# A change to a kernel

A Trainium2 kernel in Tile for eight cores. Each change is traced through the code before it is run; then its result is given, and at the end why.

## The inputs

From the reference program:

~~~python
D_MODEL = 1024
BATCH = 1
SEQ = 256
DEPTH = 2
D_PLE = 256
D_POOL = 512
D_CONV = D_MODEL - D_POOL
POOL_WINDOWS = (2, 4, 8, 16)
N_POOL_GROUPS = len(POOL_WINDOWS)
POOL_GROUP_DIM = D_POOL // N_POOL_GROUPS
CONV_WIDTH = 31
D_IN_PROJ = D_POOL + 2 * D_CONV
D_FF_DENSE = 2816
N_EXPERTS = 8
TOP_K = 2
D_FF_EXPERT = 3584
N_DENSE = (DEPTH + 1) // 2
N_MOE = DEPTH // 2
DEEPNORM_ALPHA = (2.0 * DEPTH) ** 0.25
DEEPNORM_BETA = (8.0 * DEPTH) ** -0.25
LN_EPS = 1e-5
kernel_name = "hybrid_pool_conformer_moe_deepnorm"
_drawn_inputs = setup_float32
def setup_float32(seed: int = 0) -> dict:
    key = jax.random.key(0)
    ks = iter(jax.random.split(key, 32))
    f32 = jnp.float32
    def nrm(shape, scale):
        return jax.random.normal(next(ks), shape, f32) * scale
    def gain(shape):
        return 1.0 + nrm(shape, 0.02)
    L = DEPTH
    return {
        "x": nrm((BATCH, SEQ, D_MODEL), 1.0),
        "p": nrm((DEPTH, BATCH, SEQ, D_PLE), 1.0),
        "w_in": nrm((L, D_MODEL, D_IN_PROJ), D_MODEL ** -0.5),
        "pool_w": nrm((L, N_POOL_GROUPS, POOL_GROUP_DIM, POOL_GROUP_DIM), POOL_GROUP_DIM ** -0.5),
        "pool_scale": gain((L, D_POOL)),
        "conv_w": nrm((L, CONV_WIDTH, D_CONV), CONV_WIDTH ** -0.5),
        "conv_b": nrm((L, D_CONV), 0.02),
        "conv_ln_g": gain((L, D_CONV)),
        "conv_ln_b": nrm((L, D_CONV), 0.02),
        "conv_pw": nrm((L, D_CONV, D_CONV), D_CONV ** -0.5),
        "w_out": nrm((L, D_MODEL, D_MODEL), DEEPNORM_BETA * D_MODEL ** -0.5),
        "ln1_g": gain((L, D_MODEL)),
        "ln1_b": nrm((L, D_MODEL), 0.02),
        "dense_w1": nrm((N_DENSE, D_MODEL, D_FF_DENSE), D_MODEL ** -0.5),
        "dense_w3": nrm((N_DENSE, D_MODEL, D_FF_DENSE), D_MODEL ** -0.5),
        "dense_w2": nrm((N_DENSE, D_FF_DENSE, D_MODEL), DEEPNORM_BETA * D_FF_DENSE ** -0.5),
        "router_w": nrm((N_MOE, D_MODEL, N_EXPERTS), D_MODEL ** -0.5),
        "exp_w1": nrm((N_MOE, N_EXPERTS, D_MODEL, D_FF_EXPERT), D_MODEL ** -0.5),
        "exp_w3": nrm((N_MOE, N_EXPERTS, D_MODEL, D_FF_EXPERT), D_MODEL ** -0.5),
        "exp_w2": nrm((N_MOE, N_EXPERTS, D_FF_EXPERT, D_MODEL), DEEPNORM_BETA * D_FF_EXPERT ** -0.5),
        "ln2_g": gain((L, D_MODEL)),
        "ln2_b": nrm((L, D_MODEL), 0.02),
        "ple_gate_w": nrm((L, D_MODEL, D_MODEL), D_MODEL ** -0.5),
        "ple_w": nrm((L, D_PLE, D_MODEL), DEEPNORM_BETA * D_PLE ** -0.5),
    }
def setup_float32(seed=0):
    import zlib
    import numpy as np
    out = dict(_drawn_inputs(seed))
    spreads = {}
    factors = {'pool_scale': 7.327, 'conv_b': 5.899, 'conv_ln_g': 7.109, 'conv_ln_b': 8.0}
    for name, (base, spread) in spreads.items():
        noise = np.random.default_rng([zlib.crc32(name.encode()), seed]).standard_normal(out[name].shape)
        drawn = base * np.exp(spread * noise) if base else spread * noise
        out[name] = __import__('jax').numpy.asarray(drawn.astype(out[name].dtype))
    for name, factor in factors.items():
        out[name] = (out[name] * factor).astype(out[name].dtype)
    return out
def setup_inputs():
    return {k: jnp.asarray(v).astype(jnp.bfloat16) for k, v in setup_float32(0).items()}
~~~

## The kernel

This version passes the check below. Parts that the changes do not touch are left out, as marked.

~~~python
import numpy as np
import ml_dtypes
from concourse import mybir
import concourse.bass as bass
ACT = mybir.ActivationFunctionType
OP = mybir.AluOpType
BF = mybir.dt.bfloat16
F32 = mybir.dt.float32
F32R = mybir.dt.float32r
AX = mybir.AxisListType
ALPHA = 4.0 ** 0.25
EPS = 1e-5
G = [list(range(8))]
def input_shard_spec():
    c = ("core_a", "core_b", "hbm")
    return {
        "pool_w": (None, ("core_a", "core_b"), None, "hbm"),
        "pool_scale": (None, c),
        "conv_w": (None, None, c),
        "conv_b": (None, c),
        "dense_w1": (None, None, c),
        "dense_w3": (None, None, c),
# ... lines 23 to 29 left out
    ident = np.eye(128, dtype=np.float32)
# ... lines 31 to 43 left out
def kernel(tc, ins, outs):
# ... lines 45 to 52 left out
    DEPTH = 5
    SY = mybir.DependencyInfo(mybir.DependencyClass.Sync, mybir.DependencyReason.DATA)
    def load(out, in_):
        d = nc.sync.dma_start(out=out, in_=in_)
        chain.append(d)
        return d
    def wload(out, in_):
        d = nc.sync.dma_start(out=out, in_=in_)
        if len(chain) >= DEPTH:
            tc.add_manual_dep(d.ins, chain[-DEPTH].ins.name, SY, reason="pace")
        while gates:
            tc.add_manual_dep(d.ins, gates.pop().ins.name, SY, reason="gate")
        chain.append(d)
        return d
    from contextlib import ExitStack
    with ExitStack() as es:
        cp = es.enter_context(tc.sbuf_pool(name="const", bufs=1))
        wp = es.enter_context(tc.sbuf_pool(name="wts", bufs=1))
        ap = es.enter_context(tc.sbuf_pool(name="act", bufs=1))
        a2 = es.enter_context(tc.sbuf_pool(name="act2", bufs=2))
        xp = es.enter_context(tc.sbuf_pool(name="xch", bufs=4))
        ep = es.enter_context(tc.sbuf_pool(name="exp", bufs=8))
        pp = es.enter_context(tc.psum_pool(name="ps", bufs=4))
        acc_p = es.enter_context(tc.psum_pool(name="psacc", bufs=1))
        es.enter_context(
            tc.manual_schedule(engines={mybir.EngineType.PE, mybir.EngineType.Activation, mybir.EngineType.DVE, mybir.EngineType.SP})
        )
        nc.scalar.preload_act_table(ACT.Silu)
        x_nat = xp.tile([128, 2, 1024], BF, name="x_nat", tag="X")
        xv = ins["x"][0].rearrange("(b p) c -> p b c", p=128)
        misc = cp.tile([128, 520], BF, name="misc")
        nc.scalar.dma_start(out=misc[:], in_=misc_d[:, :])
        for b in range(2):
            load(x_nat[:, b, :], xv[:, b, :])
        ident = misc[:, 0:128]
        tri = misc[:, 128:256]
        iota = misc[:, 256:512]
        iota8 = misc[:, 512:520]
        win, winp = [None] * 2, [None] * 2
        def load_vg(i, f, halves=(0, 1)):
            if 0 in halves:
                win[i] = wp.tile([128, 8, 128], BF, name="win_vg", tag="win_vg")
            src = ins["w_in"][i].rearrange("(k p) c -> p k c", p=128)
            for q in halves:
                f(win[i][:, :, 64 * q : 64 * q + 64], src[:, :, bass.ds(pid * 64 + 512 * (q + 1), 64)])
        def load_wpl(i, f):
            src = ins["w_in"][i].rearrange("(k p) c -> p k c", p=128)
            wpl = wp.tile([128, 8, 128], BF, name="win_p", tag="win_p")
            f(wpl[:], src[:, :, bass.ds((pid // 2) * 128, 128)])
            winp[i] = wpl
        load_vg(0, load)
        load_wpl(0, load)
        cw = cp.tile([31, 2, 64], BF, name="cw")
        nc.scalar.dma_start(out=cw[:], in_=ins["conv_w"].rearrange("i k c -> k i c"))
        band = cp.tile([128, 2, 256], BF, name="band")
        load(band[:], band_d[bass.ds(pid // 2, 1), :, :, :].rearrange("o p b t -> p (o b) t"))
        GBO = cp.tile([2, 2, 128], BF, name="GBO")
        for q, n in enumerate(("ln2_g", "ln2_b")):
            nc.sync.dma_start(out=GBO[q : q + 1], in_=ins[n][:, bass.ds(pid * 128, 128)].unsqueeze(0))
        vecB = cp.tile([36, 128], BF, name="vecB")
        nc.gpsimd.memset(vecB[:], 0.0)
        nc.gpsimd.dma_start(out=vecB[32:34, 0:64], in_=ins["conv_b"][:, :])
        nc.gpsimd.dma_start(out=vecB[34:36, 0:64], in_=ins["pool_scale"][:, :])
        for j, n in enumerate(("conv_ln_g", "conv_ln_b")):
            nc.gpsimd.dma_start(out=vecB[16 * j : 16 * j + 16, 64:128], in_=ins[n].rearrange("i (r c) -> (i r) c", c=64))
        vecA = cp.tile([64, 128], BF, name="vecA")
        for j, n in enumerate(("ln1_g", "ln1_b", "ln2_g", "ln2_b")):
            nc.gpsimd.dma_start(out=vecA[16 * j : 16 * j + 16, :], in_=ins[n].rearrange("i (k c) -> (i k) c", c=128))
        p_nat = cp.tile([128, 2, 2, 256], BF, name="p_nat")
        nc.gpsimd.dma_start(out=p_nat[:], in_=ins["p"][:, 0].rearrange("i (b t) c -> t i b c", t=128))
        rw8 = cp.tile([8, 128, 8], BF, name="rw8")
        nc.gpsimd.dma_start(out=rw8[:], in_=ins["router_w"][0].rearrange("(k p) e -> k p e", p=128))
        plw, WM, WC = [None] * 2, [None] * 2, [None] * 2
        def load_mix(i, rest=True):
            t = a2.tile([128, 64], BF, name="plw", tag="plw")
            wload(t[:], ins["pool_w"][i, 0])
            plw[i] = t
            t = wp.tile([128, 8, 1024], BF, name="WM", tag="WM")
            srcw = ins["w_out"][i, 0:512].rearrange("(r p) c -> p r c", p=64)
            for h in range(2):
                wload(t[0:64, 4 * h : 4 * h + 4], srcw[:, 4 * h : 4 * h + 4])
            WM[i] = t
            if rest:
                load_cpw(i)
            WC[i] = wp.tile([128, 4, 1024], BF, name="WC", tag="WC")
        def load_cpw(i):
            wload(WM[i][64:128, :, 0:512], ins["conv_pw"][i].rearrange("(r p) c -> p r c", p=64))
        def load_wc(i, h):
            srcw = ins["w_out"][i, 512:1024].rearrange("(k p) c -> p k c", p=128)
            wload(WC[i][:, 2 * h : 2 * h + 2], srcw[:, 2 * h : 2 * h + 2])
        load_mix(0)
        DN = wp.tile([128, 8704], BF, name="DN", tag="DN")
# ... lines 145 to 147 left out
        def load_dense():
            wload(dw1, ins["dense_w1"][0].rearrange("(k p) c -> p k c", p=128))
            wload(dw3, ins["dense_w3"][0].rearrange("(k p) c -> p k c", p=128))
        def load_dw2a():
            wload(dw2[:, 0:2, :], ins["dense_w2"][0, 0:256].rearrange("(k p) c -> p k c", p=128))
        def load_dw2b():
            wload(dw2[0:96, 2, :], ins["dense_w2"][0, 256:352])
        ple_w = [None] * 2
        def load_ple(i):
            g = wp.tile([128, 8, 128], BF, name="gw", tag="gw")
            w = wp.tile([128, 2, 128], BF, name="pw", tag="pw")
            wload(g[:], ins["ple_gate_w"][i].rearrange("(k p) c -> p k c", p=128)[:, :, bass.ds(pid * 128, 128)])
            wload(w[:], ins["ple_w"][i].rearrange("(k p) c -> p k c", p=128)[:, :, bass.ds(pid * 128, 128)])
            ple_w[i] = g, w
        ew = []
        pieces = [(c, j, q) for c in range(14) for j in range(3) for q in range(2)]
        def load_pieces(n):
            for _ in range(int(2 * n)):
                c, j, q = pieces.pop(0)
                if j == 0 and q == 0:
                    ew.append((
                        ep.tile([128, 8, 256], BF, name="ew1", tag="ew1"),
                        ep.tile([128, 8, 256], BF, name="ew3", tag="ew3"),
                        ep.tile([128, 2, 1024], BF, name="ew2", tag="ew2"),
                    ))
                t = ew[c][j]
                if j < 2:
                    src = ins[("exp_w1", "exp_w3")[j]][0, 0, :, c * 256 : (c + 1) * 256].rearrange("(k p) f -> p k f", p=128)
                    wload(t[:, 4 * q : 4 * q + 4], src[:, 4 * q : 4 * q + 4])
                else:
                    r = c * 256 + q * 128
                    wload(t[:, q], ins["exp_w2"][0, 0, r : r + 128, :])
        onesb = cp.tile([128, 128], BF, name="onesb")
        nc.vector.memset(onesb[:], 1.0)
        ones512 = cp.tile([128, 128], BF, name="ones512")
        nc.vector.memset(ones512[:], 1.0 / 512)
        ones1024 = cp.tile([128, 128], BF, name="ones1024")
        nc.vector.memset(ones1024[:], 1.0 / 1024)
        po = [[acc_p.tile([128, 512], F32, name=f"po{jb}{q}") for q in range(2)] for jb in range(2)]
        def warm(n, rhs=None, dst=None):
            for _ in range(n):
                if rhs is None:
                    nc.tensor.matmul(
                        (dst or po[0][0])[:].rearrange("p (a f) -> p a f", a=4), onesb[:], onesb[:].unsqueeze(1).to_broadcast([128, 4, 128]),
                        start=True, stop=True,
                    )
                else:
                    nc.tensor.matmul(
                        po[0][0][:].rearrange("p (a f) -> p a f", a=2), onesb[:], rhs.unsqueeze(1).to_broadcast([128, 2, 256]),
                        start=True, stop=True,
                    )
        warm(6)
        sls = []
        for q in range(3):
            t = cp.tile([128, 256], F32, name=f"esl{q}")
            nc.gpsimd.memset(t[:], 0.0)
            sls.append(t)
        I2 = cp.tile([128, 64], BF, name="I2")
        nc.vector.tensor_add(I2[:], ident[:, 0:64], ident[:, 64:128])
        wT = cp.tile([128, 2, 16], BF, name="wT")
        nc.vector.memset(wT[:], 0.0)
        D = []
        def build_D(i, eng):
            d = cp.tile([128, 16, 64], BF, name=f"D{i}")
            eng.tensor_tensor(
                d[:],
                I2[:].unsqueeze(1).to_broadcast([128, 16, 64]),
                wT[:, i, :].unsqueeze(2).to_broadcast([128, 16, 64]),
                OP.mult,
            )
            D.append(d)
        X = xp.tile([128, 8, 256], BF, name="X0", tag="X")
        for q in range(4):
            pt = pp.tile([128, 2, 256], BF, name="pt", tag="mm")
            for b in range(2):
                for k2 in range(2):
                    k = q * 2 + k2
                    nc.tensor.transpose(pt[:, k2, b * 128 : (b + 1) * 128], x_nat[:, b, k * 128 : (k + 1) * 128], ident)
            if q % 2 == 0:
                nc.vector.tensor_copy(X[:, 2 * q : 2 * q + 2, :], pt[:])
            else:
                nc.scalar.copy(X[:, 2 * q : 2 * q + 2, :], pt[:])
        pt = pp.tile([64, 2, 32], BF, name="ptc", tag="mm")
        for i in range(2):
            nc.tensor.transpose(pt[:, i, 0:31], cw[:, i, :], ident[0:31, 0:31])
        nc.scalar.mul(wT[0:64, :, :], pt[:].rearrange("p i (k o) -> p i k o", o=2)[:, :, :, 0], 0.5)
        nc.scalar.mul(wT[64:128, :, 0:15], pt[:, :, 0:30].rearrange("p i (k o) -> p i k o", o=2)[:, :, :, 1], 0.5)
        build_D(0, nc.vector)
        VA = cp.tile([128, 64], F32, name="VA")
        VB = cp.tile([128, 36], F32, name="VB")
        VAb = cp.tile([128, 64], BF, name="VAb")
        m01 = cp.tile([128, 2], F32, name="m01")
        pT = []
        rwf = cp.tile([128, 8, 8], F32, name="rwf")
        RW = cp.tile([1, 3, 11], F32, name="RW")
        def params_b():
            pt = pp.tile([128, 36], BF, name="ptv", tag="mm")
            nc.tensor.transpose(pt[:], vecB[:], ident[0:36, 0:36])
            nc.vector.tensor_copy(VB[:], pt[:])
        def params_a():
            pt = pp.tile([128, 64], BF, name="ptv", tag="mm")
            nc.tensor.transpose(pt[:], vecA[:], ident[0:64, 0:64])
            nc.vector.tensor_copy(VA[:], pt[:])
            nc.vector.tensor_copy(VAb[:], pt[:])
            nc.vector.tensor_copy(m01[:], ident[:, 0:2])
            params_p()
            own_tokens(X, xf0)
            load_wc(0, 0)
            load_wc(0, 1)
            load_dense()
            load_dw2b()
        def params_p():
            build_D(1, nc.gpsimd)
            for i in range(2):
                pt = pp.tile([128, 2, 256], BF, name="ptp", tag="mm")
                for k in range(2):
                    for b in range(2):
                        nc.tensor.transpose(pt[:, k, b * 128 : (b + 1) * 128], p_nat[:, i, b, k * 128 : (k + 1) * 128], ident)
                t = cp.tile([128, 2, 256], BF, name=f"pT{i}")
                nc.vector.tensor_scalar(t[:], pt[:], 0.5, None, OP.mult)
                pT.append(t)
        def params_r():
            pt = pp.tile([128, 8, 8], BF, name="ptr", tag="mm")
            for e in range(8):
                nc.tensor.transpose(pt[:, e, :], rw8[:, :, e], ident[0:8, 0:8])
            nc.vector.tensor_copy(rwf[:].rearrange("p k e -> p e k"), pt[:])
            for q in range(2):
                nc.vector.memset(po[1][q][:], 0.0)
        cgbs = []
        def params_c():
            cgb = pp.tile([1, 2, 8], F32, name="cgb", tag="mm")
            for q in range(2):
                for k in range(8):
                    c = 8 + 16 * q + k
                    nc.tensor.matmul(cgb[:, q, :], VA[:, c : c + 1], rwf[:, k, :], start=(q == 0 and k == 0), stop=(q == 1 and k == 7), skip_group_check=True)
            cgbs.append(cgb)
        def params_d():
            cgb = cgbs[0]
            nc.vector.memset(RW[:], 0.0)
            for q in range(3):
                nc.vector.memset(RW[:, q, 8 + q : 9 + q], 1.0)
            nc.vector.tensor_copy(RW[:, 0:2, 0:8], cgb[:])
            nc.vector.tensor_mul(rwf[:], rwf[:], VA[:, 8:16].unsqueeze(2).to_broadcast([128, 8, 8]))
        def coll(out, in_, **kw):
            with tc.collective(replica_groups=G, shared_outs=[out], sems=1) as cc:
                (recv,) = cc.sems
                inc = cc.remote_dma_broadcast_einops(out, in_, remote_sem=recv, **kw)
                cc.wait_inc(recv, inc, acquire=[out])
        def coll_tok(out, in_):
            with tc.collective(replica_groups=G, shared_outs=[out], sems=1) as cc:
                (recv,) = cc.sems
                inc = 0
                for b in range(2):
                    inc += cc.remote_dma_broadcast_einops(
                        out[:, b], in_[16 * b : 16 * b + 16], remote_sem=recv, repeat="R j f -> S (R j) f"
                    )
                cc.wait_inc(recv, inc, acquire=[out])
        def own_tokens(X, dst):
            v = X[:].rearrange("p k (b r j) -> p k b r j", b=2, r=8)
            dv = dst[:].rearrange("p k (b j) -> p k b j", b=2)
            for b in range(2):
                nc.vector.tensor_copy(dv[:, :, b, :], v[:, :, b, bass.ds(pidv, 1), :].rearrange("p k o j -> p k (o j)"))
        def ln_tail(sl, z, T, g, b, outs_):
# ... lines 311 to 313 left out
            mm = ap.tile([128, 32], F32, name="mm", tag="mm")[sl]
            nc.vector.tensor_copy(mm, T[:, 0, :])
            ve = ap.tile([128, 32], F32, name="ve", tag="ve")[sl]
# ... lines 317 to 319 left out
            sd = ap.tile([128, 32], F32, name="sd", tag="sd")[sl]
            nc.scalar.activation(sd, ve, ACT.Sqrt)
            nc.scalar.preload_act_table(ACT.Silu)
            nz = ap.tile([128, 8, 32], F32, name="nz", tag="nz")[sl]
            nc.vector.tensor_sub(nz, z, bt(mm))
            nc.vector.tensor_mul(nz, nz, bc(g))
            rs = ap.tile([128, 32], F32, name="rs", tag="rs")[sl]
# ... lines 327 to 331 left out
        def resid_z(xf, pm, jn, i):
            c0 = jn * 32 + i * 8
            zb = ap.tile([128, 8, 32], BF, name="zb", tag="zb")
            nc.vector.scalar_tensor_tensor(zb[:], xf, ALPHA, pm, OP.mult, OP.add)
            sq = ap.tile([128, 8, 32], BF, name="sq", tag="sq")
            nc.scalar.activation(sq[:], zb[:], ACT.Square)
            z = ap.tile([128, 8, 32], F32, name="z", tag="z")
            nc.vector.scalar_tensor_tensor(z[:], xf, ALPHA, pm, OP.mult, OP.add)
            zg = a2.tile([128, 8, 32], BF, name="zgb", tag="xb")
            zi = nc.vector.tensor_mul(zg[:], z[:], bc(VA[:, c0 : c0 + 8]))
            T = pp.tile([128, 2, 32], F32, name="T", tag="mm")
            for r in range(8):
                nc.tensor.matmul(T[:, 0, :], ones1024[:], zb[:, r, :], start=(r == 0), stop=False, skip_group_check=True)
            for r in range(8):
                nc.tensor.matmul(T[:, 1, :], ones1024[:], sq[:, r, :], start=False, stop=(r == 7), skip_group_check=True)
            ST = a2.tile([128, 48], F32, name="ST", tag="ST")
            nm = ap.tile([128, 32], F32, name="nm", tag="mm")
            nc.vector.tensor_scalar(nm[:], T[:, 0, :], -1.0, None, OP.mult)
            ve = ap.tile([128, 32], F32, name="ve", tag="ve")
            nc.vector.tensor_mul(ve[:], nm[:], nm[:])
            nc.vector.scalar_tensor_tensor(ve[:], T[:, 1, :], EPS, ve[:], OP.add, OP.subtract)
            nc.vector.tensor_scalar(ve[:], ve[:], EPS, None, OP.max)
            sd = ap.tile([128, 32], F32, name="sd", tag="sd")
            nc.scalar.activation(sd[:], ve[:], ACT.Sqrt)
            nc.scalar.preload_act_table(ACT.Silu)
            cb0 = ap.tile([128, 32], F32, name="cb0", tag="cb0")
            nc.vector.tensor_scalar(cb0[:], nm[:], m01[:, 0:1], None, OP.mult)
            nc.vector.reciprocal(ST[:, 0:32], sd[:])
            si = nc.vector.scalar_tensor_tensor(ST[:, 32:48].bitcast(BF), sd[:], m01[:, 1:2], cb0[:], OP.mult, OP.add)
            return z, zg, ST, nm, zi, si
        def coll2(o1, i1, o2, i2):
            with tc.collective(replica_groups=G, shared_outs=[o1, o2], sems=2) as cc:
                s1, s2 = cc.sems
                n1 = cc.remote_dma_broadcast_einops(o1, i1, remote_sem=s1, repeat="R p f -> S p R f")
                n2 = cc.remote_dma_broadcast_einops(o2, i2, remote_sem=s2, repeat="R p f -> S p R f")
                cc.wait_inc(s1, n1, acquire=[o1])
                cc.wait_inc(s2, n2, acquire=[o2])
        def send_z(zg, ST, name):
            Z = xp.tile([128, 8, 8, 32], BF, name=name, tag="X")
            S = ap.tile([128, 8, 48], F32, name="STr", tag="STr")
            coll2(Z[:].rearrange("p r k t -> p r (k t)"), zg[:].rearrange("p k t -> p (k t)"), S[:], ST[:])
            return Z, S
        def gb_rows(dst, w, c0, n):
            pr_ = pp.tile([2, n], F32, name="gbr", tag="mm")
            for k in range(8):
                nc.tensor.matmul(pr_[:], VAb[:, c0 + k : c0 + k + 17 : 16], w[:, k, :], start=(k == 0), stop=(k == 7))
            nc.vector.tensor_copy(dst, pr_[:])
        def mixer(i, xk, n4, xo, post, post2):
            pvg = pp.tile([128, 256], F32, name="pvg", tag="mm")
            for k in range(8):
                nc.tensor.matmul(n4(pvg[:]), win[i][:, k, :], xk(k), start=(k == 0), stop=(k == 7))
            sg = ap.tile([64, 256], F32, name="sg", tag="sg")
            nc.scalar.activation(sg[:], pvg[64:128, :], ACT.Tanh, scale=0.5)
            V2 = ap.tile([128, 288], BF, name="V2", tag="V2")
# ... lines 386 to 390 left out
            pu = pp.tile([128, 256], F32, name="pu", tag="mm")
            for k in range(8):
                nc.tensor.matmul(n4(pu[:]), winp[i][:, k, :], xk(k), start=(k == 0), stop=(k == 7))
            u = ap.tile([128, 256], BF, name="u", tag="u")
            nc.scalar.copy(u[:], pu[:])
            py = pp.tile([64, 256], F32, name="py", tag="mm")
# ... lines 397 to 399 left out
            pd = pp.tile([128, 2, 64], F32, name="pd", tag="mm")
# ... lines 401 to 404 left out
            d = ap.tile([128, 2, 64], BF, name="d", tag="d")
            nc.vector.tensor_copy(d[:], pd[:])
            ym = ap.tile([128, 8, 32], BF, name="ym", tag="ym")
# ... lines 408 to 411 left out
            ppo = pp.tile([64, 256], F32, name="ppo", tag="mm")
# ... lines 413 to 415 left out
            YA = a2.tile([128, 8, 32], BF, name="YA", tag="YA")
# ... lines 417 to 420 left out
            sq = ap.tile([128, 8, 32], BF, name="sqc", tag="sq")
            nc.scalar.activation(sq[64:128], yc, ACT.Square)
            T = pp.tile([128, 2, 32], F32, name="Tc", tag="mm")
# ... lines 424 to 427 left out
            pm = pp.tile([128, 8, 32], F32, name="pm", tag="mm")
# ... lines 429 to 435 left out
            sn = ap.tile([128, 8, 32], F32, name="sn", tag="sn")
            ln_tail(slice(64, 128), yc, T[64:128], VB[64:128, i * 8 : i * 8 + 8], VB[64:128, 16 + i * 8 : 24 + i * 8], [sn[64:128]])
            s = ap.tile([128, 8, 32], BF, name="s", tag="s")
            nc.scalar.activation(s[64:128], sn[64:128], ACT.Silu)
            nc.scalar.preload_act_table(ACT.Sqrt)
            pc = pp.tile([128, 4, 32], F32, name="pc", tag="mm")
# ... lines 442 to 447 left out
            yv = ap.tile([128, 4, 32], BF, name="yv", tag="yv")
# ... lines 449 to 457 left out
        def reduce_scatter(pf_bf, mid):
            rc = xp.tile([128, 8, 256], BF, name="rc", tag="X")
            nc.scalar.preload_act_table(ACT.Sqrt)
            coll(rc[:], pf_bf[:], rearrange="R p S t -> S p R t")
            mid()
            warm(4, pf_bf[:, 0])
            ps = pp.tile([128, 256], F32, name="rs_ps", tag="mm")
            for r in range(8):
                nc.tensor.matmul(ps[:], ident, rc[:, r, :], start=(r == 0), stop=(r == 7))
            return ps[:].rearrange("p (m t) -> p m t", m=8)
        xf0 = ap.tile([128, 8, 32], F32, name="xo", tag="xo")
# ... lines 469 to 481 left out
        x1 = ap.tile([128, 8, 32], F32, name="xn", tag="xn")
# ... lines 483 to 487 left out
        wg2 = cp.tile([2, 2, 128], BF, name="wg2")
        def ple_pre(i):
            pq = pp.tile([128, 256], F32, name="pq", tag="mm")
            for k in range(2):
                nc.tensor.matmul(pq[:], ple_w[i][1][:, k, :], pT[i][:, k, :], start=(k == 0), stop=(k == 1))
            t = ap.tile([128, 256], F32, name="pqs", tag="pqs")
            nc.vector.tensor_copy(t[:], pq[:])
            pqs.append(t)
            gb_rows(wg2[:, i, :], ple_w[i][0], 32 + i * 8, 128)
        MM = (128, 128, 96)
        rowc = pp.tile([128, 6, 2], F32, name="rowc", tag="mm")
        def rows(j):
            for m in range(3):
                for k in range(8):
                    nc.tensor.matmul(
                        rowc[0 : MM[m], 2 * m + j, :], (dw1, dw3)[j][:, k, m * 128 : m * 128 + MM[m]], VAb[:, k : k + 17 : 16],
                        start=(j == 0 and m == 0 and k == 0), stop=(j == 1 and m == 2 and k == 7), skip_group_check=True,
                    )
        rows(0)
        warm(4)
        rowb = cp.tile([128, 6, 2], BF, name="rowb")
        wr = cp.tile([2, 6, 128], BF, name="wr")
        h = ap.tile([128, 3, 256], BF, name="h", tag="hd")
        r8 = lambda a: a.rearrange("p (r t) -> p r t", r=8)
        h13s = []
        def d_up(m, mid=None):
            mm = MM[m]
            h13 = pp.tile([128, 2, 256], F32, name="h13", tag="mm")
            for j, w in enumerate((dw1, dw3)):
                for k in range(8):
                    nc.tensor.matmul(
                        r8(h13[0:mm, j, :]), w[:, k, m * 128 : m * 128 + mm], X1[:, :, k, :],
                        start=(j == 0 and k == 0), stop=False, skip_group_check=True,
                    )
                if j == 0 and mid:
                    mid()
            h13s.append(h13)
        def d_fix(m):
# ... lines 526 to 532 left out
            a1 = ap.tile([128, 256], F32, name="a1", tag=("P", "Pg")[m % 2])
            nc.vector.tensor_mul(r8(a1[0:mm]), r8(h13s[m][0:mm, 0, :]), rsx)
            sl = a2.tile([128, 256], F32, name="sl", tag="sl")
            nc.scalar.activation(sl[0:mm], a1[0:mm], ACT.Silu)
            a3 = ap.tile([128, 256], F32, name="a3", tag=("Sm", "t2")[m % 2])
            nc.vector.tensor_mul(r8(a3[0:mm]), r8(h13s[m][0:mm, 1, :]), rsx)
            return sl, a3
        def d_h(m, sl, a3):
            nc.vector.tensor_mul(h[0 : MM[m], m, :], sl[0 : MM[m]], a3[0 : MM[m]])
# ... lines 542 to 546 left out
        ptw = pp.tile([2, 6, 128], BF, name="ptw", tag="mm")
        def row_t():
            for q in range(6):
                nc.tensor.transpose(ptw[:, q, 0 : MM[q // 2]], rowb[0 : MM[q // 2], q, :], ident[0 : MM[q // 2], 0 : MM[q // 2]])
            nc.scalar.copy(wr[:, 0:2, :], ptw[:, 0:2, :])
            nc.vector.tensor_copy(wr[:, 2:4, :], ptw[:, 2:4, :])
            nc.scalar.copy(wr[:, 4:6, 0:96], ptw[:, 4:6, 0:96])
# ... lines 554 to 560 left out
        d_h(2, *f2)
        def evac_pf(pf, pa, c2):
            o = pf[:].rearrange("p s (m t) -> p m s t", m=8)[:, 2 * c2 : 2 * c2 + 2]
            src = pa[:].rearrange("p j (s t) -> p j s t", s=8)
            if c2 % 2 == 0:
                return nc.vector.tensor_copy(o, src)
            return nc.scalar.copy(o, src)
        pf = xp.tile([128, 8, 256], BF, name="pf", tag="X")
        pas = []
        def d_down(c2, ms):
            if 0 in ms:
                pas.append(pp.tile([128, 2, 256], F32, name="pa", tag="mm"))
            for j in range(2):
                c = c2 * 2 + j
                for m in ms:
                    nc.tensor.matmul(
                        pas[c2][:, j, :], dw2[0 : MM[m], m, c * 128 : (c + 1) * 128], h[0 : MM[m], m, :],
                        start=(j == 0 and m == 0), stop=(m == 2), skip_group_check=True,
                    )
        for c2 in range(3):
            d_down(c2, (0, 1))
        for c2 in range(3):
# ... lines 583 to 589 left out
        OD = wp.tile([128, 8704], BF, name="OD", tag="DN")
        O = [OD[:, 0:1024], OD[:, 1024:2048]]
        nc.gpsimd.memset(O[1], 0.0)
        NB = 8
        def ple(i, zg, ST, fill, fill2):
            Y2, S2 = send_z(zg, ST, "Y2")
            warm(6)
            Y2v = Y2[:].rearrange("p r k (b j) -> p k b r j", b=2)
            S2v = S2[:, :, 0:32].rearrange("p r (b j) -> p b r j", b=2)
            S2c = S2[0:2, :, 32:48].bitcast(BF).rearrange("p r (b j) -> p b r j", b=2)
            pg = pp.tile([128, 2, 256], F32, name="pg", tag="mm")
            for k in range(8):
                nc.tensor.matmul(n4(pg[:, 0, :]), ple_w[i][0][:, k, :], Y2v[:, k], start=(k == 0), stop=False, skip_group_check=True)
            nc.tensor.matmul(n4(pg[:, 0, :]), wg2[:, i, :], S2c, start=False, stop=False, skip_group_check=True)
            nc.tensor.matmul(n4(pg[:, 1, :]), GBO[:, i, :], S2c, start=False, stop=True, skip_group_check=True)
            zo = ap.tile([128, 256], F32, name="zo", tag="sn")
            for b in range(2):
                nc.vector.tensor_copy(
                    n4(zo[:])[:, b], Y2v[:, bass.ds(pidv, 1), b].rearrange("p o r j -> p (o r) j")
                )
            ga_ = ap.tile([128, 256], F32, name="ga_", tag="tg1")
            nc.vector.tensor_mul(n4(ga_[:]), n4(pg[:, 0, :]), S2v)
            tg = ap.tile([128, 256], F32, name="tg", tag="nz")
            nc.scalar.activation(tg[:], ga_[:], ACT.Tanh, scale=0.5)
            nc.vector.tensor_add(zo[:], pg[:, 1, :], zo[:])
            nc.vector.tensor_mul(n4(zo[:]), n4(zo[:]), S2v)
            t2 = ap.tile([128, 256], F32, name="t2", tag="t2")
            nc.vector.scalar_tensor_tensor(t2[:], tg[:], 1.0, pqs[i][:], OP.add, OP.mult)
            y3b = ap.tile([128, 256], BF, name="y3b", tag="x3b")
            fill()
            warm(4)
            gates.append(nc.vector.tensor_add(y3b[:], zo[:], t2[:]))
            fill2()
            return y3b
        n4 = lambda a: a.rearrange("p (b r j) -> p b r j", b=2, r=8)
        ps = reduce_scatter(pf, lambda: ple_pre(0))
# ... lines 626 to 631 left out
        X3 = xp.tile([128, 8, 256], BF, name="X3", tag="X")
# ... lines 633 to 635 left out
        x3 = ap.tile([128, 8, 32], F32, name="x3", tag="xo")
        gb1 = p_nat[:].rearrange("p i b c -> p (i b c)")
        def fill1():
            own_tokens(X3, x3)
            for q, n in enumerate(("ln1_g", "ln1_b")):
                nc.sync.dma_start(out=gb1[q : q + 1, :], in_=ins[n][1:2, :])
            load_pieces(6.5)
        pm = mixer(1, lambda k: X3[:, k, :], lambda a: a, x3, lambda: None, fill1)
        z = ap.tile([128, 8, 32], F32, name="z", tag="z")
        zb = ap.tile([128, 8, 32], BF, name="zb", tag="zb")
        nc.vector.scalar_tensor_tensor(zb[:], x3[:], ALPHA, pm[:], OP.mult, OP.add)
        sq = ap.tile([128, 8, 32], BF, name="sq", tag="sq")
        nc.scalar.activation(sq[:], zb[:], ACT.Square)
        nc.vector.scalar_tensor_tensor(z[:], x3[:], ALPHA, pm[:], OP.mult, OP.add)
        zg = a2.tile([128, 8, 32], BF, name="zgb", tag="xb")
        nc.vector.tensor_mul(zg[:], z[:], bc(VA[:, 8:16]))
        T = pp.tile([128, 2, 32], F32, name="T", tag="mm")
        for r in range(8):
            nc.tensor.matmul(T[:, 0, :], ones1024[:], zb[:, r, :], start=(r == 0), stop=False, skip_group_check=True)
        for r in range(8):
            nc.tensor.matmul(T[:, 1, :], ones1024[:], sq[:, r, :], start=False, stop=(r == 7), skip_group_check=True)
        yt = ap.tile([32, 8, 128], BF, name="yt", tag="yt")
        ptys = []
        for hh_ in range(2):
            pty = pp.tile([32, 4, 128], BF, name="pty", tag="mm")
            for k in range(4):
                nc.tensor.transpose(pty[:, k, :], zg[:, 4 * hh_ + k, :], ident)
            ptys.append(pty)
        nc.scalar.copy(yt[:, 0:4], ptys[0][:])
        pl = pp.tile([32, 11], F32, name="pl", tag="mm")
        for k in range(8):
            nc.tensor.matmul(pl[:, 0:8], z[:, k, :], rwf[:, k, :], start=(k == 0), stop=False, skip_group_check=True)
        nm = ap.tile([128, 32], F32, name="nm", tag="mm")
        nc.vector.tensor_scalar(nm[:], T[:, 0, :], -1.0, None, OP.mult)
        ve = ap.tile([128, 32], F32, name="ve", tag="ve")
        nc.vector.tensor_mul(ve[:], nm[:], nm[:])
        nc.vector.scalar_tensor_tensor(ve[:], T[:, 1, :], EPS, ve[:], OP.add, OP.subtract)
        nc.vector.tensor_scalar(ve[:], ve[:], EPS, None, OP.max)
        sd = ap.tile([128, 32], F32, name="sd", tag="sd")
        nc.scalar.activation(sd[:], ve[:], ACT.Sqrt)
        nc.scalar.preload_act_table(ACT.Silu)
        cpy = nc.vector.tensor_copy(yt[:, 4:8], ptys[1][:])
        rs = ap.tile([128, 32], F32, name="rs", tag="rs")
        nc.vector.reciprocal(rs[:], sd[:])
        for q, t in enumerate((nm, sd, rs)):
            nc.tensor.matmul(pl[:], t[0:1, :], RW[:, q, :], start=False, stop=(q == 2), skip_group_check=True)
        L = ap.tile([32, 11], F32, name="L", tag="L")
        nc.vector.tensor_copy(L[:], pl[:])
        m8 = ap.tile([32, 8], F32, name="m8", tag="m8")
        i8 = ap.tile([32, 8], mybir.dt.uint32, name="i8", tag="i8")
        nc.vector.max(m8[:], L[:, 0:8])
        dm = ap.tile([32, 1], F32, name="dm", tag="dm")
        nc.vector.tensor_scalar(dm[:], m8[:, 0:1], m8[:, 1:2], L[:, 10:11], OP.subtract, OP.mult)
        nc.vector.max_index(i8[:], m8[:], L[:, 0:8])
        i8f = ap.tile([32, 8], F32, name="i8f", tag="i8f")
        nc.vector.tensor_copy(i8f[:], i8[:])
        th = ap.tile([32, 1], F32, name="th", tag="th")
        nc.scalar.activation(th[:], dm[:], ACT.Tanh, scale=0.5)
        ga = ap.tile([32, 11], F32, name="ga", tag="ga")
        nc.vector.tensor_copy(ga[:, 8:11], L[:, 8:11])
        w12 = ap.tile([32, 2], F32, name="w12", tag="w12")
        gb = ap.tile([32, 8], F32, name="gb", tag="gb")
# ... lines 698 to 701 left out
        gi = nc.vector.tensor_add(ga[:, 0:8], ga[:, 0:8], gb[:])
        gates.append(cpy)
        load_pieces(0.5)
        gates.append(gi)
        load_pieces(10)
        load_ple(1)
        GA = ap.tile([128, 2, 11], F32, name="GA", tag="GA")
        XT = xp.tile([128, 2, 1024], BF, name="XT", tag="X")
        ytf = yt[:].rearrange("p k c -> p (k c)")
        with tc.collective(replica_groups=G, shared_outs=[XT[:], GA[:]], sems=2) as cc:
            sx, sg = cc.sems
            ix = ig = 0
            for b in range(2):
                ix += cc.remote_dma_broadcast_einops(XT[:, b], ytf[16 * b : 16 * b + 16], remote_sem=sx, repeat="R j f -> S (R j) f")
            for b in range(2):
                ig += cc.remote_dma_broadcast_einops(GA[:, b], ga[16 * b : 16 * b + 16], remote_sem=sg, repeat="R j f -> S (R j) f")
            cc.wait_inc(sg, ig, acquire=[GA[:]])
            cc.wait_inc(sx, ix, acquire=[XT[:]])
        nsb = ap.tile([128, 2, 128], BF, name="nsb", tag="sq")
        nc.vector.memset(nsb[:], 0.0)
        warm(4)
        hps = []
        for q in range(3):
            t = pp.tile([128, 2, 256], F32, name="eh13", tag="mm")
            nc.scalar.activation(t[:, 1, :], iota, ACT.Copy, scale=0.0)
            hps.append(t)
        gap_ = GA[:, :, bass.ds(pidv, 1)].rearrange("p b o -> p (b o)")
        mkb = ap.tile([128, 2], BF, name="mkb", tag="mkb")
        nc.vector.tensor_scalar(mkb[:], gap_, 0.0, None, OP.is_gt)
        gate = ap.tile([128, 2], F32, name="gate", tag="gate")
        nc.vector.tensor_copy(gate[:], gap_)
        nc.vector.tensor_copy(nsb[:, :, 0:2], GA[:, :, 8:10])
        pr = pp.tile([128, 4], F32, name="pr", tag="mm")
        nc.tensor.matmul(pr[:, 2:3], onesb[:], mkb[:, 0:1], start=True, stop=False, skip_group_check=True)
        nc.tensor.matmul(pr[:, 2:3], onesb[:], mkb[:, 1:2], start=False, stop=False, skip_group_check=True)
        nc.tensor.matmul(pr[:, 0:1], tri, mkb[:, 0:1], start=False, stop=False, skip_group_check=True)
        nc.tensor.matmul(pr[:, 1:2], onesb[:], mkb[:, 0:1], start=False, stop=False, skip_group_check=True)
        nc.tensor.matmul(pr[:, 1:2], tri, mkb[:, 1:2], start=False, stop=True, skip_group_check=True)
        cnt = ap.tile([1, 2], mybir.dt.int32, name="cnt", tag="cnt")
        nc.vector.tensor_scalar(cnt[:, 0:1], pr[0:1, 2:3], 1.0, None, OP.max)
        nc.vector.tensor_scalar(cnt[:, 1:2], pr[0:1, 2:3], 128.0, 511.0, OP.is_gt, OP.mult)
        rk = ap.tile([128, 2], F32, name="rk", tag="rk")
        nc.vector.scalar_tensor_tensor(rk[:], mkb[:], -256.0, pr[:, 0:2], OP.mult, OP.add)
        P = ap.tile([128, 2, 256], BF, name="P", tag="P")
        Pg = ap.tile([128, 2, 256], BF, name="Pg", tag="Pg")
        for b in range(2):
            nc.vector.tensor_scalar(P[:, b, :], iota, rk[:, b : b + 1], GA[:, b, 10:11], OP.is_equal, OP.mult)
        dyn = {"pe": [], "act": [], "dve": []}
        engs = {"pe": nc.tensor, "act": nc.scalar, "dve": nc.vector}
        for en, eng in engs.items():
            rn = eng.value_load(cnt[0:1, 0:1], min_val=1, max_val=256)
            r0 = eng.shape_register(0)
            dyn[en].append(r0)
            if en == "pe":
                eng.move_shape([r0], [[(1, rn)]])
            else:
                r1 = eng.shape_register(1)
                eng.move_shape([r0, r1], [[(1, rn)], [(1, rn), (256, 2)]])
                dyn[en].append(r1)
        def more_regs(en):
            eng = engs[en]
            rb = eng.value_load(cnt[0:1, 1:2], min_val=0, max_val=511)
            r = eng.shape_register(2)
            if en == "pe":
                r2 = eng.shape_register(1)
                eng.move_shape([r2, r], [[(1, rb + 1)], [(1, (rb + 1) // 2 + 1 - (rb + 1) // 512)]])
                dyn[en] += [r2, r]
            else:
                eng.move_shape([r], [[(1, rb + 1)]])
                dyn[en].append(r)
        dy = lambda a, en, j=0: a.shape_from_register(dyn[en][j])
        for b in range(2):
            nc.gpsimd.tensor_scalar(Pg[:, b, :], iota, rk[:, b : b + 1], gate[:, b : b + 1], OP.is_equal, OP.mult)
        XG = xp.tile([128, 8, 256], BF, name="XG", tag="X")
        R = pp.tile([128, 256], F32, name="R", tag="mm")
        for b in range(2):
            nc.tensor.matmul(dy(R[:], "pe"), nsb[:, b, :], dy(P[:, b, :], "pe"), start=(b == 0), stop=(b == 1))
        Rb = ap.tile([128, 256], BF, name="Rb", tag="zb")
        nc.vector.tensor_copy(dy(Rb[:], "dve"), dy(R[:], "dve"))
        pas = []
        def gat(kp):
            pa = po[kp // 2][kp % 2][:].rearrange("p (j t) -> p j t", j=2)
            for j in range(2):
                k = kp * 2 + j
                for b in range(2):
                    nc.tensor.matmul(
                        dy(pa[:, j, :], "pe"), XT[:, b, k * 128 : (k + 1) * 128], dy(P[:, b, :], "pe"),
                        start=(j == 0 and b == 0), stop=False, skip_group_check=True,
                    )
            pas.append(pa)
        def gat2(kp):
            pa = pas[kp]
            for j in range(2):
                k = kp * 2 + j
                nc.tensor.matmul(dy(pa[:, j, :], "pe"), gb1[:, k * 128 : (k + 1) * 128], dy(Rb[:], "pe"), start=False, stop=True, skip_group_check=True)
            if kp % 2 == 1:
                nc.vector.tensor_copy(dy(XG[:, 2 * kp : 2 * kp + 2, :], "dve", 1), dy(pa, "dve", 1))
            else:
                nc.scalar.activation(dy(XG[:, 2 * kp : 2 * kp + 2, :], "act", 1), dy(pa, "act", 1), ACT.Copy)
        for kp in range(4):
            gat(kp)
        for kp in range(4):
            gat2(kp)
        NF = 28
        wd = []
        def up(f):
            a, b3, _ = ew[f // 2]
            h13 = hps[f % 3]
            ff = f % 2
            for j, w in enumerate((a, b3)):
                for k in range(8):
                    if f in (24, 26) and k % (8 if f == 24 else 4) == 0:
                        warm(1, dst=wd[0])
                    nc.tensor.matmul(dy(h13[:, j, :], "pe"), w[:, k, ff * 128 : (ff + 1) * 128], dy(XG[:, k, :], "pe"), start=(k == 0), stop=(k == 7))
            sl = sls[f % 3]
            nc.scalar.activation(dy(sl[:], "act"), dy(h13[:, 0, :], "act"), ACT.Silu)
            hh = a2.tile([128, 256], BF, name="ehh", tag="ehh")
            nc.vector.tensor_mul(hh[:], sl[:], h13[:, 1, :])
            return hh
        def down(f, hh):
            e2 = ew[f // 2][2]
            ff = f % 2
            for q in range(2):
                nc.tensor.matmul(
                    po[0][q][:], hh[:, 0:128], e2[:, ff, q * 512 : (q + 1) * 512],
                    start=(f == 0), stop=(f == NF - 1), skip_group_check=True,
                )
            for q in range(2):
                nc.tensor.matmul(
                    dy(po[1][q][:], "pe", 1), hh[:, 128:256], dy(e2[:, ff, q * 512 : (q + 1) * 512], "pe", 1),
                    start=(f == 0), stop=(f == NF - 1), skip_group_check=True,
                )
        prev = None
        for f in range(NF):
            hh = up(f)
            if f == 0:
                for en in engs:
                    more_regs(en)
            if f == 22:
                wd.append(pp.tile([128, 512], F32, name="wd", tag="mm"))
            if f == 4:
                y1 = ap.tile([128, 8, 32], F32, name="xn", tag="xn")
                nc.vector.tensor_add(y1[:], z[:], bt(nm[:]))
                nc.vector.tensor_mul(y1[:], y1[:], bc(VA[:, 8:16]))
                nc.vector.tensor_mul(y1[:], y1[:], bt(rs[:]))
                nc.vector.tensor_add(y1[:], y1[:], bc(VA[:, 24:32]))
            if prev is not None:
                down(f - 1, prev)
                if f % 2 == 0 and (f - 1) // 2 + NB < 14:
                    load_pieces(3)
            prev = hh
            if f == 3:
                ptS = pp.tile([128, 2, 256], BF, name="ptS", tag="mm")
                for jb in range(2):
                    for b in range(2):
                        nc.tensor.transpose(ptS[:, jb, b * 128 : (b + 1) * 128], Pg[:, b, jb * 128 : (jb + 1) * 128], ident)
                Sm = ap.tile([128, 2, 256], BF, name="Sm", tag="Sm")
                for jb in range(2):
                    nc.scalar.copy(
                        Sm[:, jb].rearrange("p (s b j) -> p b s j", s=8, b=2), ptS[:, jb].rearrange("p (b s j) -> p b s j", s=8, b=2)
                    )
        down(NF - 1, prev)
        nc.vector.tensor_copy(O[0][:, 0:512], po[0][0][:])
        nc.scalar.copy(O[0][:, 512:1024], po[0][1][:])
        nc.vector.tensor_copy(dy(O[1][:, 0:512], "dve", 2), dy(po[1][0][:], "dve", 2))
        nc.scalar.activation(dy(O[1][:, 512:1024], "act", 2), dy(po[1][1][:], "act", 2), ACT.Copy)
        pf = xp.tile([128, 8, 256], BF, name="pf2", tag="X")
        for c2 in range(4):
            pa = pp.tile([128, 2, 256], F32, name="pa2", tag="mm")
            for j in range(2):
                c = c2 * 2 + j
                nc.tensor.matmul(pa[:, j, :], O[0][:, c * 128 : (c + 1) * 128], Sm[:, 0, :], start=True, stop=False)
                nc.tensor.matmul(dy(pa[:, j, :], "pe", 2), O[1][:, c * 128 : (c + 1) * 128], dy(Sm[:, 1, :], "pe", 2), start=False, stop=True)
            evac_pf(pf, pa, c2)
        ps = reduce_scatter(pf, lambda: ple_pre(1))
        _, zg4, ST4, _, _, _ = resid_z(y1[:], ps, 1, 1)
        y3b = ple(1, zg4, ST4, lambda: None, lambda: None)
        ot = ap.tile([128, 2, 128], BF, name="ot", tag="yt")
        for b in range(2):
            pt = pp.tile([128, 128], BF, name="ptf", tag="mm")
            nc.tensor.transpose(pt[:], y3b[:, b * 128 : (b + 1) * 128], ident)
            (nc.vector.tensor_copy, nc.scalar.copy)[b](ot[:, b, :], pt[:])
        OUTt = xp.tile([128, 2, 8, 128], BF, name="OUT", tag="X")
        with tc.collective(replica_groups=G, shared_outs=[OUTt[:, 0], OUTt[:, 1]], sems=2) as cc:
            incs = [
                cc.remote_dma_broadcast_einops(OUTt[:, b], ot[:, b], remote_sem=cc.sems[b], repeat="R p f -> S p R f")
                for b in range(2)
            ]
            for b in range(2):
                cc.wait_inc(cc.sems[b], incs[b], acquire=[OUTt[:, b]])
        ov = outs[0][0].rearrange("(b p) c -> p b c", p=128)
        for b in range(2):
            (nc.sync, nc.scalar)[b].dma_start(out=ov[:, b, :], in_=OUTt[:, b].rearrange("p r f -> p (r f)"))
~~~

## The check

Each version is built for the chip and then run in the instruction-level simulator with its race detector on. The run must end, and the outputs must be finite and agree with the reference within bounds. A version can fail by a data race, a semaphore race, a deadlock, NaN or inf, wrong values, a read of memory that it has not written, or a refusal by the build. The simulator fills memory that was never written with NaN and refuses most reads of bytes that still belong to an earlier tile. Tile gives a tile its slot at its first write; tiles of one tag take their slots in the order in which the code first writes them, while other ready work may be reordered; a deadlock over slots is found when the kernel is built.

## Change 1, to the kernel above

~~~diff
--- before.py
+++ after.py
@@ -160,7 +160,9 @@
             wload(w[:], ins["ple_w"][i].rearrange("(k p) c -> p k c", p=128)[:, :, bass.ds(pid * 128, 128)])
             ple_w[i] = g, w
         ew = []
-        pieces = [(c, j, q) for c in range(14) for j in range(3) for q in range(2)]
+        pieces = [(c, j, q) for c in range(12) for j in range(3) for q in range(2)]
+        pieces += [(c, j, q) for c in (12, 13) for j in range(2) for q in range(2)]
+        pieces += [(c, 2, q) for q in range(4) for c in (12, 13)]
         def load_pieces(n):
             for _ in range(int(2 * n)):
                 c, j, q = pieces.pop(0)
@@ -174,6 +176,9 @@
                 if j < 2:
                     src = ins[("exp_w1", "exp_w3")[j]][0, 0, :, c * 256 : (c + 1) * 256].rearrange("(k p) f -> p k f", p=128)
                     wload(t[:, 4 * q : 4 * q + 4], src[:, 4 * q : 4 * q + 4])
+                elif c >= 12:
+                    src = ins["exp_w2"][0, 0, c * 256 : (c + 1) * 256, :].rearrange("(k p) f -> p k f", p=128)
+                    wload(t[:, :, 256 * q : 256 * q + 256], src[:, :, 256 * q : 256 * q + 256])
                 else:
                     r = c * 256 + q * 128
                     wload(t[:, q], ins["exp_w2"][0, 0, r : r + 128, :])
@@ -767,7 +772,7 @@
                 eng.move_shape([r2, r], [[(1, rb + 1)], [(1, (rb + 1) // 2 + 1 - (rb + 1) // 512)]])
                 dyn[en] += [r2, r]
             else:
-                eng.move_shape([r], [[(1, rb + 1)]])
+                eng.move_shape([r], [[(1, (rb + 1) // 2 + 1 - (rb + 1) // 512)]])
                 dyn[en].append(r)
         dy = lambda a, en, j=0: a.shape_from_register(dyn[en][j])
         for b in range(2):
@@ -803,7 +808,7 @@
         for kp in range(4):
             gat2(kp)
         NF = 28
-        wd = []
+        wd, hx = [], []
         def up(f):
             a, b3, _ = ew[f // 2]
             h13 = hps[f % 3]
@@ -815,7 +820,11 @@
                     nc.tensor.matmul(dy(h13[:, j, :], "pe"), w[:, k, ff * 128 : (ff + 1) * 128], dy(XG[:, k, :], "pe"), start=(k == 0), stop=(k == 7))
             sl = sls[f % 3]
             nc.scalar.activation(dy(sl[:], "act"), dy(h13[:, 0, :], "act"), ACT.Silu)
-            hh = a2.tile([128, 256], BF, name="ehh", tag="ehh")
+            if f < NF - 4:
+                hh = a2.tile([128, 256], BF, name="ehh", tag="ehh")
+            else:
+                hh = ap.tile([128, 256], BF, name=f"ehh{f}")
+                hx.append(hh)
             nc.vector.tensor_mul(hh[:], sl[:], h13[:, 1, :])
             return hh
         def down(f, hh):
@@ -845,10 +854,10 @@
                 nc.vector.tensor_mul(y1[:], y1[:], bc(VA[:, 8:16]))
                 nc.vector.tensor_mul(y1[:], y1[:], bt(rs[:]))
                 nc.vector.tensor_add(y1[:], y1[:], bc(VA[:, 24:32]))
-            if prev is not None:
+            if prev is not None and f <= NF - 4:
                 down(f - 1, prev)
                 if f % 2 == 0 and (f - 1) // 2 + NB < 14:
-                    load_pieces(3)
+                    load_pieces(3 if f < 10 else 4)
             prev = hh
             if f == 3:
                 ptS = pp.tile([128, 2, 256], BF, name="ptS", tag="mm")
@@ -860,20 +869,54 @@
                     nc.scalar.copy(
                         Sm[:, jb].rearrange("p (s b j) -> p b s j", s=8, b=2), ptS[:, jb].rearrange("p (b s j) -> p b s j", s=8, b=2)
                     )
-        down(NF - 1, prev)
-        nc.vector.tensor_copy(O[0][:, 0:512], po[0][0][:])
-        nc.scalar.copy(O[0][:, 512:1024], po[0][1][:])
-        nc.vector.tensor_copy(dy(O[1][:, 0:512], "dve", 2), dy(po[1][0][:], "dve", 2))
-        nc.scalar.activation(dy(O[1][:, 512:1024], "act", 2), dy(po[1][1][:], "act", 2), ACT.Copy)
-        pf = xp.tile([128, 8, 256], BF, name="pf2", tag="X")
-        for c2 in range(4):
+        pf = xp.tile([128, 2, 8, 128], BF, name="pf2", tag="X")
+        for cb in range(4):
+            q, h0 = cb // 2, 256 * (cb % 2)
+            cols = slice(256 * cb, 256 * cb + 256)
+            for f in range(NF - 4, NF):
+                e2 = ew[f // 2][2][:, f % 2, cols]
+                hh = hx[f - NF + 4]
+                nc.tensor.matmul(
+                    po[0][q][:, h0 : h0 + 256], hh[:, 0:128], e2, start=False, stop=(f == NF - 1), skip_group_check=True,
+                )
+                nc.tensor.matmul(
+                    dy(po[1][q][:, h0 : h0 + 256], "pe", 2), hh[:, 128:256], dy(e2, "pe", 2),
+                    start=False, stop=(f == NF - 1), skip_group_check=True,
+                )
+            if cb % 2:
+                nc.vector.tensor_copy(O[0][:, cols], po[0][q][:, h0 : h0 + 256])
+                nc.scalar.activation(dy(O[1][:, cols], "act", 2), dy(po[1][q][:, h0 : h0 + 256], "act", 2), ACT.Copy)
+            else:
+                nc.scalar.copy(O[0][:, cols], po[0][q][:, h0 : h0 + 256])
+                nc.vector.tensor_copy(dy(O[1][:, cols], "dve", 2), dy(po[1][q][:, h0 : h0 + 256], "dve", 2))
             pa = pp.tile([128, 2, 256], F32, name="pa2", tag="mm")
             for j in range(2):
-                c = c2 * 2 + j
+                c = cb * 2 + j
                 nc.tensor.matmul(pa[:, j, :], O[0][:, c * 128 : (c + 1) * 128], Sm[:, 0, :], start=True, stop=False)
                 nc.tensor.matmul(dy(pa[:, j, :], "pe", 2), O[1][:, c * 128 : (c + 1) * 128], dy(Sm[:, 1, :], "pe", 2), start=False, stop=True)
-            evac_pf(pf, pa, c2)
-        ps = reduce_scatter(pf, lambda: ple_pre(1))
+            o = pf[:, q].rearrange("p s (m t) -> p m s t", m=4)
+            for j in range(2):
+                (nc.vector.tensor_copy, nc.scalar.copy)[j](
+                    o[:, 2 * (cb % 2) + j], pa[:, j, :].rearrange("p (s t) -> p s t", s=8)
+                )
+        rc = xp.tile([128, 2, 8, 128], BF, name="rc2", tag="X")
+        nc.scalar.preload_act_table(ACT.Sqrt)
+        with tc.collective(replica_groups=G, shared_outs=[rc[:, 0], rc[:, 1]], sems=2) as cc:
+            incs = [
+                cc.remote_dma_broadcast_einops(rc[:, q], pf[:, q], remote_sem=cc.sems[q], rearrange="R p S t -> S p R t")
+                for q in range(2)
+            ]
+            for q in range(2):
+                cc.wait_inc(cc.sems[q], incs[q], acquire=[rc[:, q]])
+        ple_pre(1)
+        warm(4, pf[:, 0].rearrange("p s t -> p (s t)")[:, 0:256])
+        ps = pp.tile([128, 256], F32, name="rs_ps", tag="mm")
+        for q in range(2):
+            for r in range(8):
+                nc.tensor.matmul(
+                    ps[:, 128 * q : 128 * q + 128], ident, rc[:, q, r, :], start=(q == 0 and r == 0), stop=(q == 1 and r == 7), skip_group_check=True
+                )
+        ps = ps[:].rearrange("p (m t) -> p m t", m=8)
         _, zg4, ST4, _, _, _ = resid_z(y1[:], ps, 1, 1)
         y3b = ple(1, zg4, ST4, lambda: None, lambda: None)
         ot = ap.tile([128, 2, 128], BF, name="ot", tag="yt")
~~~

### Trace

1. Hunks in order.
   - `pieces`: order of the weight loads for chunks 12 and 13; tags `ew1`, `ew3`, `ew2` (8 slots each).
   - `load_pieces`: `exp_w2` of chunks 12 and 13 loaded by four 256-column blocks.
   - `more_regs`: the third shape register of ACT and DVE changes length.
   - `hx` and `hh`: four untagged [128,256] BF tiles in `ap`.
   - Loop: `down` stops at f = 24; `load_pieces(4)` from f = 10.
   - Tail: the last four downs run by 256-column block over the `po` banks; evacuation into `O`; `pa2`; `pf2` as [128,2,8,128].
   - Exchange: `rc2` under tag `X`, a collective with two semaphores, and two column ranges in `rs_ps`.

2. Do the piece counts match? The old list has 14·3·2 = 84 entries; the new one has 72 + 8 + 8 = 88. The old loop loads 6 pieces at f = 2, 4, 6, 8, 10, 12, which is 36, so 48 are loaded before it. The printed calls give 13 + 1 + 20 = 34; the other 14 lie in lines left out, and 48 is exactly eight chunks. The new loop loads 4·6 + 2·8 = 40, and 48 + 40 = 88. The count closes.

3. Slots at f = 10: the eight pieces are `ew1` and `ew3` of chunks 12 and 13. Chunk 12 takes chunk 4's slots, last read by `up(9)`. Chunk 13 takes chunk 5's, still to be read by `up(11)`, which is written later in the code. Can that lock? The SP load waits for the PE's `up(11)`, and `up(11)` needs only chunk 5, `XG` and `hps`, none of which come from a later SP entry. SP stalls for a while and there is no cycle. At f = 12 the `ew2` loads follow `down(11)`, the last reader of chunk 5's `ew2`. `ew[12]` and `ew[13]` are appended in index order.

4. The block load: `src` is [128,2,1024] with row c·256 + k·128 + p, and the destination is `t[:, :, 256*q : 256*q+256]`. The old form put row c·256 + q·128 + p at `t[p, q]`. The mapping is the same, and q = 0..3 covers all 1024 columns.

5. Registers: `rb` is 0 or 511. For 0, (1)//2 + 1 − 0 = 1; for 511, 256 + 1 − 1 = 256. ACT and DVE index 2 is now used only on 256-wide views. On PE, `dyn` is [r0, full, half], so `down` keeps index 1 and the tail uses index 2. The lengths agree.

6. PSUM bits with `rb` = 0. In the loop `down` writes only column 0 of `po[1][q]`, while the tail also writes column 256 with `start=False`. What is there? The f = 0 `start=True` matmul cleared the bits of the whole bank in all four quadrants; the Trainium skill's PSUM page gives that zero region. The first tail matmul therefore overwrites column 256 and the next three add. With at most 128 tokens, columns 128 and up of `sls` are zero from the memset and those of `h13` are zero from the scaled copy, so the value is 0. `Sm`'s second block is zero as well. With `rb` = 511 the loop has set all 512 columns and the tail adds. Both cases are right.

7. Bank sharing. cb = 1 writes columns 256:512 of `po[0][0]` while ACT may still read 0:256 of it. They are one tensor and one bank, and Tile orders two engines on a bank within a tensor. DVE and ACT reading the two halves of `pa` fall under the same tracking; `row_t` reads `ptw` that way too. No unordered pair remains.

8. Layout: c = 2cb + j = 4q + 2(cb%2) + j, and `o[:, 2 * (cb % 2) + j]` writes that m within half q. The send maps [p, S, 128] to [p, R, 128]. In `ps`, column 128q + 32m + t gives the index 4q + m after the m = 8 rearrange. For q = 1 the bits were cleared by the first matmul, so r = 0 overwrites and the others add. Each half has its own semaphore and its own `wait_inc` with `acquire`, so neither wait can count the other's increments.

9. Do the untagged tiles share one slot? `ap` has bufs=1, and all four `hx` tiles are live until cb = 3, so a shared slot would lock. `t = cp.tile([128, 256], F32, name=f"esl{q}")` makes three simultaneously live tiles from one variable in a bufs=1 pool, so the given name is the tag. Four separate slots follow: 4·512 = 2048 bytes more per partition, and no SBUF tag is removed.

10. Does that fit? Bytes per partition, printed tiles only, before the change:
    - `ep`: 8·(4096·3) = 98304. `xp`: 4·4096 = 16384.
    - `wp`: 2048 + 2048 + 16384 + 8192 + 17408 + 2048 + 512 = 48640.
    - `cp`: misc 1040, cw 256, band 1024, GBO 512, vecA and vecB 512, p_nat 2048, rw8 2048, three ones tiles 768, esl 3072, I2 128, wT 64, D 4096, VA 256, VB 144, VAb 128, m01 8, pT 2048, rwf 256, RW 132, wg2 512, rowb 24, wr 1536: 20612.
    - `a2`: 2·(128 + 512 + 192 + 512 + 1024 + 512) = 5760.
    - `ap`: mm, ve, sd, rs, cb0 640; nz, z, sg, sn, xo, xn, pqs, tg1 8192; zb, sq, u, ym, s, x3b 3072; STr 1536; V2 576; d and yv 512; hd 1536; P, Pg, Sm, t2 4096; yt 2048: 22208. The small router tiles (L, m8, i8, dm, i8f, th, ga, w12, gb, GA, mkb, gate, cnt, rk) add about 348: 22556.

    The sum is 98304 + 16384 + 48640 + 20612 + 5760 + 22556 = 212256, before padding and before any tile in the lines left out.

11. The Trainium skill's SBUF page gives 224 KiB active less a 16 KiB descriptor scratch, about 208 KiB = 212992. The earlier kernel fits with at most 736 bytes to spare. With 2048 more the total is at least 214304, over by 1312. Padding and unseen tiles only add to it. The earlier code's reuse of tags (`a1` on `P`, `ot` on `yt`, `OD` on `DN`) agrees with a full memory.

12. Could a new tile share space with another? `pf2` and `rc2` stay under `X` at 4096 bytes, the same as before. The `ehh` tag keeps its two slots for f < 24. Nothing offsets the growth.

13. Weighing: loads, registers, PSUM bits, layout and semaphores close. The one fault found is space, met at build time on every schedule, if the usable limit is the 208 KiB that the page gives as approximate. The forecast is that the build refuses the kernel because the four `ehh{f}` tiles in `ap` do not fit. The doubt lies in the exact limit.

Verdict before the run: the build refuses it (chance of passing: 30 in 100).

### Result

The version was refused by the build.

~~~text
ValueError: Not enough space for pool "exp" with 96 kb per partition, max_allocated=0 in MemoryType.SB. There was 94.25 kb per partition left
Pool allocated at kernel.py:86
~~~

## Trying a fix

Steps 9 to 11 found this fault. Pool "exp" needs 96 kb and 94.25 remain: 1.75 kb, or 1792 bytes, are missing after the four `ehh{f}` slots took 2048. The repair can house these live tiles in four existing, dead slots of `ap`.

~~~diff
--- before.py
+++ after.py
@@ -824,5 +824,5 @@
                 hh = a2.tile([128, 256], BF, name="ehh", tag="ehh")
             else:
-                hh = ap.tile([128, 256], BF, name=f"ehh{f}")
+                hh = ap.tile([128, 256], BF, name=f"ehh{f}", tag=("u", "ym", "s", "hd")[f - NF + 4])
                 hx.append(hh)
             nc.vector.tensor_mul(hh[:], sl[:], h13[:, 1, :])
~~~

The tags `u`, `ym` and `s` hold 512 bytes each and `hd` holds 1536, so no slot grows and 2048 bytes return, against 1792 missing. Their printed earlier tiles were last read in the mixer or the dense part, and no later tile uses these tags, so all four `hx` tiles can stay live without a slot cycle. The remaining risk is a second fault in the new tail or exchange that the space error hid; steps 3 to 8 found none. Chance of passing: 80 in 100.

The patched version passed the check.

The run confirms that moving the four `ehh{f}` tiles closes the space fault; the patched version was not run on a chip. This cures the fault and gives up no part of the change: the four tiles stay separate and live together. The last readers of `u`, `ym` and `s`, and some of `hd`, lie in left-out lines. `V2`, a mixer slot of 576 bytes, could have housed one tile too. No run tested the exchange or the tail alone.

## Why change 1 failed

The rule that decides the case comes from the message: the slots of all SBUF pools that are open together must fit in one partition, and the pool it names is the one that no longer fits in what is left, here `exp`, whose own tiles did not change. Before the change the last `hh` tiles took turns in the two `ehh` slots of `a2`, and the kernel had 256 bytes to spare.

On a chip. The build refuses this version, so no program exists and nothing reaches a chip.

The trace in hindsight. Steps 9 to 11 decided it, and the cause is the real one. Step 11's overrun of at least 1312 bytes lies 480 below the build's shortfall; the padding that the step allowed for makes up part of that difference, and the limit is given only as about 208 KiB.

The result settles the doubt over that limit far enough for the verdict. It also settles step 9: because the earlier kernel fitted, the growth was at least the shortfall, which three slots of 512 cannot give and four can. The 14 pieces of step 2 rested on left-out lines. The patched version passes with the loads, registers, PSUM writes and split exchange of steps 2 to 8, so those closures stand in the simulator, step 6 only for the values of `rb` that occurred in the run, which the result does not give.

To carry over. When a change adds names or tags to any pool of a nearly full SBUF, add up every pool's slots per partition in bytes, each tag counted as its largest tile, padded to 32 bytes, times its bufs, and see whether tags whose tiles are dead by then have slots of at least the same size.
